# A change to a kernel

A Trainium2 kernel in raw Bass. Each change is traced through the code before it is run; then its result is given, and at the end why.

## The inputs

From the reference program:

~~~python
D_MODEL = 1024
BATCH = 1
SEQ = 256
DEPTH = 4
N_MIXERS = 3
N_A = (DEPTH + 2) // 3
N_B = (DEPTH + 1) // 3
N_C = DEPTH // 3
BLOCK = 128
N_META = 16
PAD = BLOCK - N_META
NEG = -1e30
DEEPNORM_ALPHA = (2.0 * DEPTH) ** 0.25
DEEPNORM_BETA = (8.0 * DEPTH) ** -0.25
LN_EPS = 1e-5
RMS_EPS = 1e-6
FOX_HEADS = 16
FOX_HEAD_DIM = 64
FOX_GATE_BIAS = 4.0
SWA_Q_HEADS = 16
SWA_KV_HEADS = 2
SWA_HEAD_DIM = 64
WINDOW = 128
ROPE_THETA = 500000.0
ROPE_DIM = SWA_HEAD_DIM // 4
MLA_HEADS = 16
MLA_Q_LORA = 384
MLA_KV_LORA = 256
MLA_NOPE = 64
MLA_ROPE = 32
MLA_V = 64
MLA_ROPE_THETA = 10000.0
D_FF = 2816
CONV_W = 3
kernel_name = "hybrid_fox_swa_mla_convffn_trunk"
~~~

The reference program's inputs, by name, type and shape:

~~~text
x: float32 [1, 256, 1024]
meta_tokens: float32 [16, 1024]
ln1_g: float32 [4, 1024]
ln1_b: float32 [4, 1024]
ln2_g: float32 [4, 1024]
ln2_b: float32 [4, 1024]
fox_w_in: float32 [2, 1024, 3088]
fox_b_f: float32 [2, 16]
fox_w_o: float32 [2, 1024, 1024]
swa_w_in: float32 [1, 1024, 1280]
swa_sinks: float32 [1, 16]
swa_w_o: float32 [1, 1024, 1024]
mla_w_a: float32 [1, 1024, 672]
mla_g_q: float32 [1, 384]
mla_g_kv: float32 [1, 256]
mla_w_uq: float32 [1, 384, 1536]
mla_w_ukv: float32 [1, 256, 2048]
mla_w_o: float32 [1, 1024, 1024]
ffn_w_in: float32 [4, 1024, 5632]
ffn_conv_w: float32 [4, 3, 5632]
ffn_conv_b: float32 [4, 5632]
ffn_w_out: float32 [4, 2816, 1024]
~~~

## The kernel

This version passes the check below. Parts that the changes do not touch are left out, as marked.

~~~python
from contextlib import ExitStack
import numpy as np
import concourse.bass as bass
from concourse import mybir
F32 = mybir.dt.float32
F32R = mybir.dt.float32r
ALU = mybir.AluOpType
ACT = mybir.ActivationFunctionType
P = 128
D = 1024
DC = D // P
SEQ = 256
N_META = 16
T = SEQ + N_META
# ... lines 15 to 19 left out
HEADS = 16
HD = 64
ROPE_DIM = HD // 4
WINDOW = 128
Q_LORA, KV_LORA, MLA_ROPE = 384, 256, 32
D_FF = 2816
FC = D_FF // P
FA = 13
SPLIT = (FA + 1) // 2
LAT = 8
UNIT = 8 * P
RING = 4
CENTER_DVE = 5
AHEAD = RING - 1
BANKS = 4
O_LEAD, O_LED = 2, 6
# ... lines 36 to 41 stand in the diff
PCOL = (0, P, 3 * P)
PW = PCOL[2] + T
TAIL = T - 2 * P
PT1, PT2, PTW = T, T + P + TAIL, T + P + 2 * TAIL
KINDS = tuple(("fox", "swa", "mla")[i % 3] for i in range(DEPTH))
K_ROWS = {"fox": HD + 1, "swa": HD, "mla": HD + MLA_ROPE}
SCALE = {"fox": HD ** -0.5, "swa": HD ** -0.5, "mla": (HD + MLA_ROPE) ** -0.5}
class Stage:
    def __init__(self, name, panels, units, body=None, banks=BANKS, shift=0):
# ... lines 51 to 74 stand in the diff
    return Stage(name, [[(3 * j + u, t, k) for u, t, k in one] for j in range(DC)], 3 * DC, 4)
# ... lines 76 to 82 stand in the diff
    u = p = 0
    layers = []
    for kind in KINDS:
        stages = {}
        for s in MIXER[kind] + FFN:
            stages[s.name] = (s, u, p)
            u += s.units
            p += len(s.panels)
        layers.append(stages)
    return layers, u, p
LAYERS, N_UNITS, _ = plan()
NEXT = [s for a, kind in enumerate(KINDS) for s in
# ... lines 95 to 110 left out
CONST, N_CONST = const_columns()
INITS = 8
def build_program(nc, x, weights, consts, out):
    with ExitStack() as ctx:
        def sb(name, shape, dt=F32):
            return ctx.enter_context(nc.sbuf_tensor(name, shape, dt))
        def sem(name):
            return ctx.enter_context(nc.semaphore(name))
        h_all = sb("h", [P, DC + 2, T])
        h, squares = h_all[:, 0:DC], h_all[:, DC:DC + 2]
        h_hi = sb("h_hi", [P, DC, ROW], F32R)[:, :, 0:T]
        h_lo = sb("h_lo", [P, DC, ROW], F32R)[:, :, 0:T]
        hid_hi = sb("hid_hi", [P, FA, ROW], F32R)[:, :, 0:T]
        hid_lo = sb("hid_lo", [P, FA, ROW], F32R)[:, :, 0:T]
        with nc.sbuf_tensor("keys", [P, HEADS, T], F32) as keys:
            pass
        hid2 = sb("hid2", [P, 2, FC - FA, ROW], F32R)[:, :, :, 0:T]
        queries = sb("queries", [P, HEADS, T])
        q_rope = sb("q_rope", [P, 4, T])
        v_tok = sb("v_tok", [P, 3, D])
        raw = [sb(f"raw{s}", [P, UNIT]) for s in range(RING)]
        w_hi = [sb(f"w_hi{s}", [P, UNIT], F32R) for s in range(RING)]
        w_lo = [sb(f"w_lo{s}", [P, UNIT], F32R) for s in range(RING)]
# ... lines 134 to 137 left out
        probs = sb("probs", [P, 4, PW])
        probs_t = sb("probs_t", [P, 2, PTW])
        stats = sb("stats", [P, 2, 2, 3])
        neg_sinks = sb("neg_sinks", [P, HEADS])
        sink_exp = sb("sink_exp", [P, 2, 3])
        rinv = sb("rinv", [P, 2, 3])
        y = sb("y", [P, 4, T])
        gated = sb("gated", [P, T])
# ... lines 146 to 151 stand in the diff
            return cst[0:rows, a:b]
        mean_sq, mean = y[:, 2, :], y[:, 3, :]
        ident, ones = c("ident"), c("ones")
        ln_par = c("ln").rearrange("p (n two k) -> p n two k", two=2, k=DC)
        conv_par = c("conv").rearrange("p (l j w) -> p l j w", l=DEPTH, w=4)
        gate_w = c("gate_w").rearrange("p (n k m) -> p n k m", n=2, k=DC)
        x_view = x.rearrange("k p t -> p k t")
        raw_landed = [sem(f"raw_landed{s}") for s in range(RING)]
        x_landed = [sem(f"x_landed{n}") for n in range(X_PARTS)]
        const_landed, out_stored = sem("const_landed"), sem("out_stored")
        hi_ready, lo_ready, w_used = sem("hi_ready"), sem("lo_ready"), sem("w_used")
        panel_done, bank_free = sem("panel_done"), sem("bank_free")
        init_done = sem("init_done")
        mean_done, mean_squared, mean_copied = sem("mean_done"), sem("mean_squared"), sem("mean_copied")
        sq_mean_done, var_done, std_done = sem("sq_mean_done"), sem("var_done"), sem("std_done")
        sums_added, centered = sem("sums_added"), sem("centered")
        squared, rescaled, norm_hi = sem("squared"), sem("rescaled"), sem("norm_hi")
        affine_done, h_ready, out_ready = sem("affine_done"), sem("h_ready"), sem("out_ready")
        taken, scored, masked = sem("taken"), sem("scored"), sem("masked")
        exped, normed, transposed = sem("exped"), sem("normed"), sem("transposed")
        pt_copied, mixed = sem("pt_copied"), sem("mixed")
        o_hi, o_split = sem("o_hi"), sem("o_split")
        v_turned, v_copied = sem("v_turned"), sem("v_copied")
# ... lines 175 to 182 stand in the diff
        class Own:
            def __init__(self, eng, s):
                self.eng, self.s, self.base, self.k = eng, s, 0, 0
                self.i, self.per, self.looping = 0, 0, False
            def turn(self, i, per, first=0):
                if not self.looping:
                    self.base += self.k
                self.i, self.per, self.k, self.looping = i, per, 0, True
# ... lines 191 to 195 left out
            def link(self, ins):
                ins.then_inc(self.s, 1)
                self.k += 1
                value = self.i * self.per + (self.off + self.k) if self.looping else self.base + self.k
                self.eng.wait_ge(self.s, value)
        def bank(p, n=BANKS):
            return ps[:, p % n, 0:T]
# ... lines 203 to 205 left out
        def v_t(m):
            return q_rope[:, m % 4, :]
# ... lines 208 to 212 left out
        def turns(eng, n, emit, first=0):
# ... lines 214 to 220 left out
        def _(sp):
# ... lines 222 to 228 left out
            def unit(u, s):
                sp.wait_ge(lo_ready, u - (RING - 1))
                src = weights[u] if isinstance(u, int) else weights[bass.ds(u, 1)].rearrange("a p n -> p (a n)")
# ... lines 232 to 243 left out
        def _(pe):
# ... lines 245 to 286 left out
            def gemm(layer, name, rhs, ready=None, after=None, lead=0, straight=False, led=0):
                s, u0, p0 = LAYERS[layer][name]
                t0 = LAST_FROM.get(name, 0) if layer == DEPTH - 1 else 0
                def turn(i):
                    for j in range(s.body):
                        if isinstance(i, int) and i == 0 and j < lead:
                            if j == 0:
                                leading_panels(s, u0, p0, rhs, ready, lead, t0, range(led, DC))
                        else:
                            panel(s, u0, p0, i, j, rhs, ready, t0)
                        if after is not None:
                            after(i, j)
                if straight:
                    for i in range(s.turns):
                        turn(i)
                elif lead:
                    turn(0)
                    turns(pe, s.turns, turn, first=1)
                else:
                    turns(pe, s.turns, turn)
# ... lines 307 to 310 left out
            def from_latent(first):
                return lambda k: (hid_hi[:, LAT + first + k, :], hid_lo[:, LAT + first + k, :])
# ... lines 313 to 317 left out
            def turn_value(m, where):
                b = ps[:, where]
                for ch in (2, 0, 1):
                    a, e = ch * P, min(T, (ch + 1) * P)
                    t = pe.transpose(b[0:e - a, ch * P:(ch + 1) * P], v_t(m)[:, a:e], ident)
                t.then_inc(v_turned, 1)
# ... lines 324 to 365 left out
            def mix(a, kind, m):
                pe.wait_ge(pt_copied, HEADS * a + 2 * m + 2)
                pe.wait_ge(o_split, PAIRS * a + m)
                for n, (t, lo, c0) in enumerate(((0, 0, 0), (1, P, PT1), (2, 2 * P, PT2))):
                    for s in range(2):
                        hn = 2 * m + s
                        col = (hn // 8 if kind == "swa" else hn) * HD
                        ins = pe.matmul(ps[HD * s:HD * s + HD, 6, lo:T], v_tok[:, t, col:col + HD],
                                        probs_t[:, s, c0:c0 + T - lo], start=n == 0, stop=n == 2)
                ins.then_inc(mixed, 1)
# ... lines 376 to 400 left out
            def lead_o(a, kind, ks):
                s, u0, p0 = LAYERS[a]["o"]
                t0 = LAST_FROM["o"] if a == DEPTH - 1 else 0
                leading_panels(s, u0, p0, from_first, lambda k: o_ready(a, kind, k), O_LEAD, t0, ks)
            n_swap = [0]
            n_fox = 0
            for a, kind in enumerate(KINDS):
# ... lines 408 to 462 left out
                elif kind == "swa":
                    perm = c("perm_swa")
                    gemm(a, "vk", from_h, nr, lead=2)
                    sq, uq, pq = LAYERS[a]["q"]
                    pv = LAYERS[a]["vk"][2]
                    first_swap = n_swap[0]
                    def swap(src, done, where=7):
                        pe.wait_ge(bank_free, done)
                        if n_swap[0] >= first_swap + 2:
                            pe.wait_ge(roped, n_swap[0])
                        pe.matmul(ps[:, where, 0:T], perm, src, start=True, stop=True).then_inc(swapped, 1)
                        n_swap[0] += 1
                    base = n_swap[0] + 1
                    for m in range(PAIRS + 2):
                        if m >= 2:
                            pe.wait_ge(roped, base + m - 1)
                            score_pair(a, kind, m - 2)
                        if m == 3:
                            pe.wait_ge(v_copied, n_v[0] + 1)
# ... lines 482 to 490 left out
                        if m == 0:
                            swap(q_rope[:, 0, :], pv + 2, 6)
                            turn_value(1, 4)
                        if m >= 3:
                            mix(a, kind, m - 3)
                        if m >= PAIRS:
                            lead_o(a, kind, (range(3, 4), range(5, O_LED))[m - PAIRS])
                    n_v[0] += 1
# ... lines 499 to 581 stand in the diff
                output(2 * a, "o", from_first, lambda k: o_ready(a, kind, k), after_o, O_LEAD, O_LED)
                gemm(a, "up", from_h, norm_ready(2 * a + 1), lead=3)
                output(2 * a + 1, "down", from_hidden, lambda k: pe.wait_ge(hid_ready, FC * a + k + 1))
        @block.scalar
        def _(act):
            own = Own(act, act_own)
            def split_hi(u):
                u, slot, rounds = u
                act.wait_ge(raw_landed[slot], rounds * 16)
                if not (isinstance(u, int) and u < RING):
                    act.wait_ge(w_used, u - (RING - 1))
                act.activation(w_hi[slot][:], raw[slot][:], ACT.Copy).then_inc(hi_ready, 1)
            def units_of(layer, name, i, j):
                s, u0, _ = LAYERS[layer][name]
                for u in s.new_units(j):
                    first = u0 + u + AHEAD
# ... lines 598 to 602 left out
            def gemm(layer, name, evac=None, links=0, straight=False):
                s, _, p0 = LAYERS[layer][name]
                def turn(i):
                    own.turn(i, links)
                    for j in range(s.body):
                        for u in units_of(layer, name, i, j):
                            split_hi(u)
                        if evac is not None:
                            evac(i, j, i * s.body + (p0 + j))
                if straight:
                    for i in range(s.turns):
                        turn(i)
                else:
                    turns(act, s.turns, turn)
                own.turned(s.turns)
            n_v = [0]
            def copy_value(m, where):
                act.wait_ge(v_turned, n_v[0] + m + 1)
                b = ps[:, where]
                act.activation(v_tok[0:16, 2, m * P:(m + 1) * P], b[0:16, 2 * P:3 * P], ACT.Copy)
                act.activation(v_tok[:, 0:2, m * P:(m + 1) * P],
                               b[:, 0:2 * P].rearrange("p (c n) -> p c n", c=2), ACT.Copy).then_inc(v_copied, 1)
            def exps(a, kind, hn):
# ... lines 626 to 629 left out
                if kind == "swa":
                    a0, _ = CONST["sinks"]
# ... lines 632 to 639 left out
            def copy_turned(a, hn):
                s = hn % 2
                act.wait_ge(transposed, HEADS * a + hn + 1)
                if hn >= 2:
                    act.wait_ge(mixed, PAIRS * a + hn // 2)
                act.activation(probs_t[:, s, 0:PT2], ps[:, 4 + s, 0:PT2], ACT.Copy)
                act.activation(probs_t[0:TAIL, s, PT2:PTW], ps[0:TAIL, 4 + s, PT2:PTW],
                               ACT.Copy).then_inc(pt_copied, 1)
# ... lines 648 to 650 left out
            def split_panel(a, name, j):
                for u in units_of(a, name, 0, j):
                    split_hi(u)
# ... lines 654 to 696 left out
            for a, kind in enumerate(KINDS):
# ... lines 698 to 721 left out
                    def take_q(m):
                        act.wait_ge(panel_done, pq + 2 * m + 1)
                        act.activation(queries[:, m, :], bank(pq + 2 * m, 2), ACT.Copy,
                                       scale=SCALE["fox"]).then_inc(taken, 1)
# ... lines 726 to 750 left out
                elif kind == "swa":
# ... lines 752 to 771 left out
                    n_v[0] += 1
                else:
                    pa = LAYERS[a]["a"][2]
                    g0 = CONST["rms_g"][0]
                    def open_latent(k):
                        act.wait_ge(panel_done, pa + k + 1)
                        if k >= 4:
                            act.wait_ge(lat_sum, k - 3)
# ... lines 780 to 818 stand in the diff
                out_hi(a, PAIRS - 1)
                output(2 * a, "o")
                pu = LAYERS[a]["up"][2]
                def silu(k, slot):
                    act.wait_ge(bank_free, k * 2 + (pu + 1 - 2 * FC * a))
                    act.activation(y[:, 2 * slot, :], y[:, 2 * slot, :], ACT.Silu).then_inc(silu_done, 1)
                def hidden_hi(k, dst):
                    act.wait_ge(gate_mul, k + 1)
                    act.activation(dst, gated[:], ACT.Copy).then_inc(hid_hi_done, 1)
                def up_turn(least):
                    def turn(i):
                        for j in range(4):
# ... lines 831 to 844 left out
                            act.wait_ge(panel_done, i * 4 + (pu + j + 1))
                            act.activation(y[:, j, :], bank(pu + j), ACT.Identity,
                                           scale=col(2), bias=col(3)).then_inc(conv_begun, 1)
# ... lines 848 to 855 left out
        def _(pool):
            own = Own(pool, pool_own)
            pool.memset(dec[:].bitcast(F32), 0.0).then_inc(init_done, 1)
            pool.memset(eps[:, 0:1], LN_EPS).then_inc(init_done, 1)
            pool.memset(eps[:, 1:2], RMS_EPS).then_inc(init_done, 1)
# ... lines 861 to 903 left out
        def _(dve):
            own = Own(dve, dve_own)
            copy = dve.tensor_copy
            def tt(out_, a_, b_, op):
                return dve.tensor_tensor(out_, a_, b_, op)
            def split_lo(u, slot):
                dve.wait_ge(hi_ready, u + 1)
                tt(w_lo[slot][:], raw[slot][:], w_hi[slot][:].bitcast(F32), ALU.subtract).then_inc(lo_ready, 1)
            def split_units(layer, name, i, j):
                s, u0, _ = LAYERS[layer][name]
                for u in s.new_units(j):
                    first = u0 + u + AHEAD
                    if isinstance(i, int) and i * s.body_units + first >= N_UNITS:
                        continue
                    split_lo(i * s.body_units + first, first % RING)
            def gemm(layer, name, evac, links=0, before=None, straight=False, late=None):
                s, u0, p0 = LAYERS[layer][name]
                def turn(i):
                    if links is not None:
                        own.turn(i, links)
                    for j in range(s.body):
# ... lines 925 to 935 left out
                        dve.wait_ge(panel_done, i * s.body + (p0 + j + 1))
# ... lines 937 to 946 left out
            def rope(qn, swap_no, cos, sin, dst, rows=P, where=7):
                tt(y[0:rows, 0, :], qn[0:rows], cos[0:rows], ALU.mult)
                dve.wait_ge(swapped, swap_no)
                own.link(tt(y[0:rows, 1, :], ps[0:rows, where, 0:T], sin[0:rows], ALU.mult))
                return tt(dst, y[0:rows, 0, :], y[0:rows, 1, :], ALU.add)
            def mask_scores(a, kind, hn):
                h0, s = HEADS * a, hn % 2
                mask = c("mask_window" if kind == "swa" else "mask_causal")
                dve.wait_ge(scored, h0 + hn + 1)
                for ch, (lo, hi) in enumerate(CHUNKS):
# ... lines 957 to 963 stand in the diff
            def normalise(a, kind, hn):
                h0, s = HEADS * a, hn % 2
                dve.wait_ge(exped, h0 + hn + 1)
                total = stats[:, s, 1, :]
                if kind == "swa":
                    own.link(tt(rinv[:, s, :], total, sink_exp[:, s, :], ALU.add))
                    total = rinv[:, s, :]
                own.link(dve.reciprocal(rinv[:, s, :], total))
                for ch, (lo, hi) in enumerate(CHUNKS):
                    pr = probs[0:hi - lo, hn % 4, PCOL[ch]:PCOL[ch] + hi]
                    ins = dve.tensor_scalar(pr, pr, rinv[0:hi - lo, s, ch:ch + 1], None, ALU.mult)
                ins.then_inc(normed, 1)
            def out_lo(a, m):
                dve.wait_ge(o_hi, PAIRS * a + m + 1)
                tt(hid_lo[:, m, :], ps[:, 6, 0:T], hid_hi[:, m, :].bitcast(F32), ALU.subtract).then_inc(o_split, 1)
            def output(n, stage):
# ... lines 980 to 989 left out
                def before(i, j):
# ... lines 991 to 997 left out
                def join(i, j, b, pn):
                    k = i * 4 + j
                    dve.scalar_tensor_tensor(h[:, k, :], h[:, k, :], ALPHA, b,
                                             ALU.mult, ALU.add).then_inc(bank_free, 1)
# ... lines 1002 to 1007 left out
                for k in range(CENTER_DVE):
                    ins = tt(h[:, k, :], h[:, k, :], ps[:, 5, 0:T], ALU.subtract)
# ... lines 1010 to 1031 left out
            for a, kind in enumerate(KINDS):
# ... lines 1033 to 1072 left out
                    def take_k(m):
                        dve.wait_ge(panel_done, pq + 2 * m + 2)
                        b = bank(pq + 2 * m + 1, 2)
                        copy(keys[:, m, :], b).then_inc(bank_free, 2)
# ... lines 1077 to 1089 left out
                elif kind == "swa":
                    cos, sin = c("cos_swa"), c("sin_swa")
                    pq = LAYERS[a]["q"][2]
                    def vk_evac(i, j, b, pn):
                        copy(v_t(1) if j == 0 else q_rope[:, 0, :], b).then_inc(bank_free, 1)
                    pv = LAYERS[a]["vk"][2]
                    split_units(a, "vk", 0, 0)
                    for j in range(2):
                        dve.wait_ge(panel_done, pv + j + 1)
                        vk_evac(0, j, bank(pv + j), pv + j)
                    split_units(a, "vk", 0, 1)
                    dve.wait_ge(bank_free, pv + 2)
                    n_swap += 1
                    n_v += 1
                    base = n_swap
                    def rope_keys():
                        own.link(rope(q_rope[:, 0, :], base, cos, sin, q_rope[:, 0, :], where=6))
                        for g in range(2):
                            for r in range(2):
                                ins = copy(keys[64 * r:64 * r + 64, g, :], q_rope[64 * g:64 * g + 64, 0, :])
                        ins.then_inc(roped, 1)
                    def rope_q(m):
                        dve.wait_ge(roped, base + m)
                        qn = queries[:, m, :]
                        rope(qn, base + m + 1, cos, sin, qn).then_inc(roped, 1)
                    for m in range(PAIRS + 2):
# ... lines 1116 to 1125 left out
                        if m < PAIRS:
                            split_units(a, "q", 0, m)
                            dve.wait_ge(panel_done, pq + m + 1)
                            dve.tensor_scalar(queries[:, m, :], bank(pq + m, 2), SCALE["swa"], None,
                                              ALU.mult).then_inc(bank_free, 1)
                            dve.wait_ge(bank_free, pq + m + 1)
                        if m == 0:
                            rope_keys()
                    n_swap += 8
# ... lines 1135 to 1147 stand in the diff
                            return
                        dve.wait_ge(lat_hi, j + 1)
# ... lines 1150 to 1157 stand in the diff
                        dve.wait_ge(swapped, base)
                        tt(scores[0:32, 1, 0:T], ps[0:32, 7, 0:T], sin[0:32], ALU.mult).then_inc(roped, 1)
# ... lines 1160 to 1170 stand in the diff
                        own.link(tt(y[:, 1, :], ps[:, 7, 0:T], sin, ALU.mult))
                        for t in range(4):
# ... lines 1173 to 1226 stand in the diff
                def conv(i, j, b, pn):
                    idx = i * 4 + j
                    par = conv_par[:, a]
                    col = (lambda w: par[:, idx, w:w + 1]) if isinstance(idx, int) else \
                        (lambda w: par[:, bass.ds(idx, 1), w])
                    yj = y[:, j, :]
                    dve.wait_ge(conv_begun, i * 4 + (2 * FC * a + j + 1))
                    own.link(dve.scalar_tensor_tensor(yj[:, 1:T], b[:, 0:T - 1], col(1), yj[:, 1:T],
                                                      ALU.mult, ALU.add))
                    dve.scalar_tensor_tensor(yj[:, 2:T], b[:, 0:T - 2], col(0), yj[:, 2:T],
                                             ALU.mult, ALU.add).then_inc(bank_free, 1)
                gemm(a, "up", conv, links=4)
                output(2 * a + 1, "down")
def panels(w):
    k, n = w.shape
    return w.reshape(k // P, P, n // P, P).transpose(2, 1, 0, 3)
def units(w, per_unit=1):
    a = panels(w)
    n, _, kt, _ = a.shape
    a = a.reshape(n // per_unit, per_unit, P, kt, P).transpose(0, 2, 1, 3, 4).reshape(n // per_unit, P, -1)
    full = np.zeros((a.shape[0], P, UNIT), a.dtype)
    full[:, :, :a.shape[2]] = a
    return full
# ... lines 1250 to 1257 left out
def layer_units(a, kind, inp):
    j = a // 3
    if kind == "fox":
        w = inp["fox_w_in"][j]
        qk = np.stack([units(w[:, :D]), units(w[:, D:2 * D])], 1).reshape(2 * DC, P, UNIT)
        mixer = [units(w[:, 2 * D:3 * D]), qk, units(inp["fox_w_o"][j])]
    elif kind == "swa":
        w = inp["swa_w_in"][j]
        kd = 2 * HD
        mixer = [units(m) for m in (w[:, D + kd:], w[:, D:D + kd], w[:, :D], inp["swa_w_o"][j])]
    else:
        wa = inp["mla_w_a"][j]
        wide = np.zeros((D, 6 * P), wa.dtype)
# ... lines 1271 to 1282 stand in the diff
def rope_tables(dim, theta, period):
    inv = (np.float32(theta) ** (-np.arange(0, dim, 2, dtype=np.float32) / np.float32(dim))).astype(np.float32)
    ang = np.arange(T, dtype=np.float32)[:, None] * inv[None, :]
    cos, sin = np.ones((P, T), np.float32), np.zeros((P, T), np.float32)
    perm = np.zeros((P, P), np.float32)
    half = dim // 2
    for p in range(P):
# ... lines 1290 to 1299 left out
        for ch, (lo, hi) in enumerate(CHUNKS):
# ... lines 1301 to 1305 left out
def const_block(inp):
    block = np.zeros((P, N_CONST), np.float32)
    def put(name, a, rows=P):
        lo, hi = CONST[name]
# ... lines 1310 to 1337 left out
    inp = {k: np.asarray(v) for k, v in inputs.items()}
# ... lines 1339 to 1352 left out
~~~

## The check

Each version is built for the chip and then run in the instruction-level simulator with its race detector on. The run must end, and the outputs must be finite and agree with the reference within bounds. A version can fail by a data race, a semaphore race, a deadlock, NaN or inf, wrong values, a read of memory that it has not written, or a refusal by the build. The simulator fills memory that was never written with NaN and refuses most reads of bytes that still belong to an earlier tile. The race detector takes semaphore waits and drains, with what follows from them, as order. Queue order serves between TensorE's matmuls and transposes, except in the row-tile case below; on another engine it does not order a compute instruction's write after an earlier compute instruction's read, whatever the distance. It also counts as data races, when nothing orders them, two engines on one PSUM bank and 32-partition quadrant, reads included; two matmuls from different row tiles of one tiling mode into one bank and quadrant; and two Pool instructions in which different Q7 cores both read or both write the same 16 partitions, the cores being counted from each operand's start partition. A wait on an engine's compute instruction covers its earlier compute instructions. Most reads of SBUF or PSUM bytes last written under another tensor's name are refused, padding included.

## Change 1, to the kernel above

~~~diff
--- before.py
+++ after.py
@@ -36,6 +36,7 @@
 X_PARTS = 2
 ROW = 288
 PAIRS = HEADS // 2
+ROPED0 = 1 + PAIRS + 1
 CHUNKS = ((0, N_META), (N_META, N_META + P), (N_META + P, T))
 SCOL = (0, 16, 160, 432)
 SW = SCOL[3]
@@ -51,24 +52,21 @@
         self.name, self.panels, self.units, self.banks, self.shift = name, panels, units, banks, shift
         self.body = body or len(panels)
         self.turns = len(panels) // self.body
-        self.body_units = units // self.turns
+        self.body_units = units // max(1, self.turns)
     def new_units(self, j):
         before = {u for p in self.panels[:j] for u, _, _ in p}
         return sorted({u for u, _, _ in self.panels[j]} - before)
 def whole(name, n, body=None, banks=BANKS, shift=0):
     return Stage(name, [[(j, k, k) for k in range(DC)] for j in range(n)], n, body, banks, shift)
-PAIR_TILES = (Q_LORA // P, KV_LORA // P, KV_LORA // P)
-ROPE_AFTER = 2
-RK = Q_LORA // P
+QT, KT = Q_LORA // P, KV_LORA // P
+ROPE_PANELS = 4
+def rope_head(name):
+    return Stage(name, [[(0, r * QT + k, k) for k in range(QT)] for r in range(2)], 1, banks=2)
 def latent_pairs(name):
-    one = [[(sum(PAIR_TILES[:w]) + k, k) for k in range(PAIR_TILES[w])] for w in range(3)]
-    rope = [[(r * RK + k, k) for k in range(RK)] for r in range(2)]
-    groups = [rope] + [one] * ROPE_AFTER + [rope] + [one] * (PAIRS - ROPE_AFTER)
-    return Stage(name, [[(u, t, k) for t, k in p] for u, g in enumerate(groups) for p in g], PAIRS + 2, banks=2)
-def pair_panel_at(m):
-    return 3 * m + (2 if m < ROPE_AFTER else 4)
-def rope_panel_at(r):
-    return r if r < 2 else 3 * ROPE_AFTER + r
+    sizes = [QT] * (ROPE_PANELS - 2) + [QT, KT] * PAIRS
+    first = [sum(sizes[:j]) for j in range(len(sizes))]
+    panels = [[((f + k) // DC, (f + k) % DC, k) for k in range(n)] for f, n in zip(first, sizes)]
+    return Stage(name, panels, -(-sum(sizes) // DC), banks=2)
 DOWN_TILES = (8, 7, 7)
 def down(name):
     one = [(u, t, sum(DOWN_TILES[:u]) + t) for u in range(3) for t in range(DOWN_TILES[u])]
@@ -76,7 +74,7 @@
 MIXER = {
     "fox": [whole("v", 8, 4), whole("qk", 16, banks=2), whole("o", 8, 4)],
     "swa": [whole("vk", 2), whole("q", 8, banks=2), whole("o", 8, 4, shift=2)],
-    "mla": [whole("a", 6), latent_pairs("qkv"), whole("o", 8, 4)],
+    "mla": [whole("a", 6), rope_head("r"), Stage("vt", [], 2, body=1), latent_pairs("qk"), whole("o", 8, 4)],
 }
 FFN = [whole("up", 2 * FC, 4), down("down")]
 def plan():
@@ -146,6 +144,8 @@
         totals = sb("totals", [P, 2, T])
         rstd = sb("rstd", [P, T])
         eps = sb("eps", [P, 4])
+        lat_col = sb("lat_col", [P, 2, 3])
+        q_scale = sb("q_scale", [P, 3])
         ps = ctx.enter_context(nc.psum_tensor("ps", [P, 8, 512], F32))
         def c(name, rows=P):
             a, b = CONST[name]
@@ -175,8 +175,9 @@
         gate_done, gate_act, decay_done = sem("gate_done"), sem("gate_act"), sem("decay_done")
         swapped, roped, rope_key = sem("swapped"), sem("roped"), sem("rope_key")
         key_roped = sem("key_roped")
-        lat_sq, lat_sum, lat_std, lat_hi = (
-            sem(n) for n in ("lat_sq", "lat_sum", "lat_std", "lat_hi"))
+        lat_sq, lat_sum, lat_std, lat_hi, lat_scale = (
+            sem(n) for n in ("lat_sq", "lat_sum", "lat_std", "lat_hi", "lat_scale"))
+        vt_done, vt_copied, q_taken = (sem(n) for n in ("vt_done", "vt_copied", "q_taken"))
         conv_begun, silu_done, gate_mul, hid_hi_done, hid_ready = (
             sem(n) for n in ("conv_begun", "silu_done", "gate_mul", "hid_hi_done", "hid_ready"))
         dve_own, act_own, pool_own = sem("dve_own"), sem("act_own"), sem("pool_own")
@@ -499,83 +500,94 @@
                 else:
                     perm = c("perm_mla")
                     pa = LAYERS[a]["a"][2]
-                    sq, uq, pq = LAYERS[a]["qkv"]
+                    sr, ur, pr = LAYERS[a]["r"]
+                    _, uv, _ = LAYERS[a]["vt"]
+                    sq, uq, pq = LAYERS[a]["qk"]
                     def sum_squares(ks):
+                        is_q = ks[0] == 0
                         for k in ks:
                             pe.wait_ge(lat_sq, k + 1)
-                            pe.matmul(ps[:, 5 if k < 3 else 6, 0:T], ones, y[:, k % 4, :],
-                                      start=k in (0, 3), stop=k in (2, 4)).then_inc(lat_sum, 1)
-                    def swap(src, done):
-                        pe.wait_ge(bank_free, done)
+                            if not is_q:
+                                pe.matmul(ps[:, 6, 0:T], ones, y[:, k % 4, :], start=k == ks[0], stop=k == ks[-1])
+                        cols = ((0, P), (N_META, N_META + P), (N_META + P, T)) if is_q else \
+                            ((0, P), (P, 2 * P), (2 * P, T))
+                        for n, (lo, hi) in enumerate(cols):
+                            for k in ks:
+                                ins = pe.matmul(ps[0:hi - lo, 5 if is_q else 4, n:n + 1], y[:, k % 4, lo:hi],
+                                                ones[:, 0:1], start=k == ks[0], stop=k == ks[-1])
+                        ins.then_inc(lat_sum, len(ks))
+                    def swap(src):
                         pe.wait_ge(roped, n_swap[0])
                         pe.matmul(ps[:, 7, 0:T], perm, src, start=True, stop=True).then_inc(swapped, 1)
                         n_swap[0] += 1
                     def after_a(i, j):
                         if j == 3:
-                            sum_squares(range(3))
+                            sum_squares(range(QT))
                         if j == 5:
-                            sum_squares((3, 4))
-                    def latent_panel(j, first):
-                        panel(sq, uq, pq, 0, j, from_latent(first), None, 0)
+                            sum_squares(range(QT, QT + KT))
                     def swap_rope(r):
-                        if r >= 2:
-                            pe.wait_ge(v_copied, n_v[0] + r - 1)
-                        swap(y[:, 2 + r % 2, :], pq + rope_panel_at(r) + 1)
+                        pe.wait_ge(bank_free, pr + r + 1)
+                        swap(y[:, 2 + r % 2, :])
+                    def value_panel(n):
+                        chunk, half = n // 2, n % 2
+                        lo, hi = chunk * P, min(T, (chunk + 1) * P)
+                        if n >= 2:
+                            pe.wait_ge(vt_copied, n - 1)
+                        out_ = ps[0:hi - lo, 2 + n % 2]
+                        for k in range(KT):
+                            slot = (uv + k) % RING
+                            if n == 0:
+                                pe.wait_ge(lo_ready, uv + k + 1)
+                            whi, wlo = (w[slot][:, half * 512:half * 512 + 512] for w in (w_hi, w_lo))
+                            xhi, xlo = (x[:, LAT + QT + k, lo:hi] for x in (hid_hi, hid_lo))
+                            m = pe.matmul(out_, xhi, whi, start=k == 0, stop=False)
+                            if n == 0 and k == 0:
+                                m.then_inc(w_used, 1)
+                            pe.matmul(out_, xlo, whi, start=False, stop=False)
+                            m = pe.matmul(out_, xhi, wlo, start=False, stop=k == KT - 1)
+                            if n == 5 and k == 0:
+                                m.then_inc(w_used, 1)
+                        m.then_inc(vt_done, 1)
                     base = n_swap[0]
                     gemm(a, "a", from_h, nr, after=after_a, lead=3)
-                    pe.wait_ge(bank_free, pa + 3)
-                    latent_panel(0, 0)
-                    swap(gated[:], pa + 6)
-                    latent_panel(1, 0)
-                    pe.wait_ge(bank_free, pa + 5)
+                    pe.wait_ge(bank_free, pa + 4)
+                    panel(sr, ur, pr, 0, 0, from_latent(0), None, 0)
+                    panel(sr, ur, pr, 0, 1, from_latent(0), None, 0)
+                    pe.wait_ge(bank_free, pa + 6)
+                    swap(gated[:])
+                    for n in range(6):
+                        value_panel(n)
+                        if n in (1, 3):
+                            swap_rope(n // 2)
+                    for r in range(2):
+                        panel(sq, uq, pq, 0, r, from_latent(0), None, 0)
                     for m in range(PAIRS + 1):
-                        p = pair_panel_at(m)
-                        if m == 0:
-                            latent_panel(p, 0)
-                            swap_rope(0)
-                        elif m < PAIRS:
-                            latent_panel(p, 0)
+                        p = pq + 2 + 2 * m
+                        if m >= 3:
+                            mix(a, kind, m - 3)
                         if m == 1:
-                            pe.wait_ge(roped, base + 2)
                             pe.wait_ge(rope_key, 1)
+                            pe.wait_ge(vt_copied, 6)
+                            swap_rope(2)
                         if m == 3:
-                            pe.wait_ge(roped, base + 3)
-                        if m == 5:
-                            pe.wait_ge(roped, base + 4)
-                        if m == 7:
-                            pe.wait_ge(roped, base + 5)
+                            swap_rope(3)
                         if m:
-                            pe.wait_ge(bank_free, pq + pair_panel_at(m - 1) + 2)
+                            pe.wait_ge(roped, base + 2 + (m - 1) // 2)
+                            pe.wait_ge(q_taken, m)
+                            pe.wait_ge(bank_free, p)
                             score(a, kind, 2 * m - 2)
                             score(a, kind, 2 * m - 1)
+                        if m < PAIRS:
+                            panel(sq, uq, pq, 0, 2 + 2 * m, from_latent(0), None, 0)
                         if m >= 2:
                             turn(a, 2 * m - 4)
                             turn(a, 2 * m - 3)
                         if m < PAIRS:
-                            latent_panel(p + 1, 3)
-                            latent_panel(p + 2, 3)
-                        if m == 0:
-                            swap_rope(1)
-                        if m == ROPE_AFTER - 1:
-                            latent_panel(rope_panel_at(2), 0)
-                            latent_panel(rope_panel_at(3), 0)
-                        if m == ROPE_AFTER:
-                            swap_rope(2)
-                        if m == ROPE_AFTER + 1:
-                            swap_rope(3)
-                        if m:
-                            pe.wait_ge(bank_free, pq + pair_panel_at(m - 1) + 3)
-                            pe.wait_ge(roped, n_swap[0])
-                            if m >= 2:
-                                pe.wait_ge(v_copied, n_v[0] + m - 1)
-                            turn_value(m - 1, 7)
+                            panel(sq, uq, pq, 0, 3 + 2 * m, from_latent(QT), None, 0)
                         if m == PAIRS:
                             lead_o(a, kind, range(0, 5))
-                        if m >= 2:
                             mix(a, kind, m - 2)
-                    n_v[0] += 8
-                    pe.wait_ge(v_copied, n_v[0])
-                    lead_o(a, kind, range(5, O_LED))
+                            lead_o(a, kind, range(5, O_LED))
                 def after_o(i, j):
                     if i * 4 + j == O_LEAD - 1:
                         pe.wait_ge(masked, HEADS * (a + 1))
@@ -780,39 +792,76 @@
                         act.activation(y[:, k % 4, :], bank(pa + k), ACT.Square).then_inc(lat_sq, 1)
                         act.activation(hid_hi[:, LAT + k, :], bank(pa + k), ACT.Identity,
                                        scale=cst[:, g0 + k:g0 + k + 1]).then_inc(lat_hi, 1)
-                    def latent_root(n):
-                        act.wait_ge(lat_sum, (3, 5)[n])
+                    def latent_root(dst, src, n):
                         over = (SCALE["mla"] ** -2, 1.0)[n]
-                        act.activation(squares[:, n, :], ps[:, 5 + n, 0:T], ACT.Sqrt,
-                                       scale=float(D) / (Q_LORA, KV_LORA)[n] * over,
-                                       bias=eps[:, (3, 1)[n]:(4, 2)[n]]).then_inc(lat_std, 1)
+                        rows = dst.shape[0]
+                        return act.activation(dst, src, ACT.Sqrt, scale=float(D) / (Q_LORA, KV_LORA)[n] * over,
+                                              bias=eps[0:rows, (3, 1)[n]:(4, 2)[n]])
                     def after_a(i, j, pn):
                         if j < 5:
                             open_latent(j)
                         if j < 4:
                             affine(2 * a - 1, (2 * j, 2 * j + 1))
-                        if j == 4:
-                            latent_root(0)
                     gemm(a, "a", after_a)
-                    split_panel(a, "qkv", 0)
-                    latent_root(1)
+                    act.wait_ge(lat_sum, QT + KT)
+                    latent_root(lat_col[:, 1, 0:2], ps[:, 4, 0:2], 1)
+                    latent_root(lat_col[0:N_META, 1, 2:3], ps[0:N_META, 4, 2:3], 1)
+                    latent_root(lat_col[:, 0, :], ps[:, 5, 0:3], 0).then_inc(lat_std, 1)
+                    latent_root(squares[:, 1, :], ps[:, 6, 0:T], 1).then_inc(lat_std, 1)
+                    def split_unit(u):
+                        split_hi((u, u % RING, u // RING + 1))
+                    sr, ur, pr = LAYERS[a]["r"]
+                    _, uv, _ = LAYERS[a]["vt"]
+                    sq, _, pq = LAYERS[a]["qk"]
+                    def take_r(r):
+                        p = pr + r
+                        act.wait_ge(panel_done, p + 1)
+                        if r >= 2:
+                            act.wait_ge(roped, ROPED0 + r)
+                        act.activation(y[:, 2 + r % 2, :], bank(p, 2), ACT.Copy).then_inc(bank_free, 1)
+                    def copy_vt(n):
+                        chunk, half = n // 2, n % 2
+                        rows = min(T, (chunk + 1) * P) - chunk * P
+                        act.wait_ge(vt_done, n + 1)
+                        if n == 0:
+                            act.wait_ge(lat_scale, 1)
+                        act.activation(v_tok[0:rows, chunk, half * 512:half * 512 + 512], ps[0:rows, 2 + n % 2],
+                                       ACT.Copy, scale=lat_col[0:rows, 1, chunk:chunk + 1]).then_inc(vt_copied, 1)
+                    def take_q(m):
+                        p = pq + 2 + 2 * m
+                        act.wait_ge(panel_done, p + 1)
+                        for s in range(2):
+                            ins = act.activation(queries[0:HD, 2 * m + s, :], bank(p, 2)[HD * s:HD * s + HD], ACT.Copy)
+                        ins.then_inc(q_taken, 1)
+                    for r in range(2):
+                        take_r(r)
+                    split_unit(ur + AHEAD)
+                    for n in range(6):
+                        copy_vt(n)
+                        if n == 0:
+                            split_unit(uv + AHEAD)
+                    split_unit(uv + 1 + AHEAD)
+                    for r in range(2):
+                        split_panel(a, "qk", r)
+                        take_r(2 + r)
                     for m in range(PAIRS + 1):
                         if m >= 3:
                             out_hi(a, m - 3)
-                        if m < PAIRS:
-                            split_panel(a, "qkv", pair_panel_at(m))
                         if m:
                             exps(a, kind, 2 * m - 2)
-                        if m >= 2:
+                        if m < PAIRS:
+                            take_q(m)
+                            split_panel(a, "qk", 2 + 2 * m)
+                        if m == PAIRS:
                             copy_turned(a, 2 * m - 4)
                             copy_turned(a, 2 * m - 3)
                         if m:
                             exps(a, kind, 2 * m - 1)
-                        if m == ROPE_AFTER - 1:
-                            split_panel(a, "qkv", rope_panel_at(2))
-                        if m:
-                            copy_value(m - 1, 7)
-                    n_v[0] += 8
+                        if m < PAIRS:
+                            split_panel(a, "qk", 3 + 2 * m)
+                        if 2 <= m < PAIRS:
+                            copy_turned(a, 2 * m - 4)
+                            copy_turned(a, 2 * m - 3)
                 out_hi(a, PAIRS - 2)
                 copy_turned(a, HEADS - 2)
                 copy_turned(a, HEADS - 1)
@@ -957,7 +1006,7 @@
                     r, cols = hi - lo, slice(SCOL[ch], SCOL[ch + 1])
                     ins = dve.tensor_tensor_reduce(
                         out=scores[0:r, s, cols], in0=ps[0:r, 2 + s, cols],
-                        in1=mask[0:r, cols], scale=-1.0,
+                        in1=mask[0:r, cols], scale=q_scale[0:r, ch:ch + 1] if kind == "mla" else -1.0,
                         scalar=neg_sinks[0:r, hn:hn + 1] if kind == "swa" else 3.0e38, op0=ALU.add, op1=ALU.min,
                         accum_out=stats[0:r, s, 0, ch:ch + 1])
                 ins.then_inc(masked, 1)
@@ -1135,13 +1184,10 @@
                 else:
                     cos, sin = c("cos_mla"), c("sin_mla")
                     g0 = CONST["rms_g"][0]
-                    sq, _, pq = LAYERS[a]["qkv"]
-                    def latent_rstd(n):
-                        dve.wait_ge(lat_std, n + 1)
-                        own.link(dve.reciprocal(squares[:, n, :], squares[:, n, :]))
-                    def before_a(i, j):
-                        if j == 5:
-                            latent_rstd(0)
+                    sr, ur, pr = LAYERS[a]["r"]
+                    _, uv, _ = LAYERS[a]["vt"]
+                    sq, _, pq = LAYERS[a]["qk"]
+                    kv_rstd = squares[:, 1, :]
                     def close_latent(i, j, b, pn):
                         if j == 5:
                             copy(gated[:], b).then_inc(bank_free, 1)
@@ -1150,8 +1196,14 @@
                         dve.scalar_tensor_tensor(hid_lo[:, LAT + j, :], b, cst[:, g0 + j:g0 + j + 1],
                                                  hid_hi[:, LAT + j, :].bitcast(F32), ALU.mult,
                                                  ALU.subtract).then_inc(bank_free, 1)
-                    q_rstd, kv_rstd = squares[:, 0, :], squares[:, 1, :]
-                    gemm(a, "a", close_latent, links=None, before=before_a, straight=True)
+                    def split_unit(u):
+                        split_lo(u, u % RING)
+                    def scales():
+                        dve.wait_ge(lat_std, 1)
+                        dve.reciprocal(lat_col[0:N_META, 1, 2:3], lat_col[0:N_META, 1, 2:3])
+                        dve.reciprocal(lat_col[:, 1, 0:2], lat_col[:, 1, 0:2]).then_inc(lat_scale, 1)
+                        own.link(dve.reciprocal(q_scale[:], lat_col[:, 0, :]))
+                        own.link(dve.tensor_scalar(q_scale[:], q_scale[:], -1.0, None, ALU.mult))
                     def rope_key_rows():
                         dve.wait_ge(bank_free, LAYERS[a]["a"][2] + 6)
                         own.link(tt(scores[0:32, 0, 0:T], gated[0:32, :], cos[0:32], ALU.mult))
@@ -1160,11 +1212,9 @@
                         dve.wait_ge(roped, base)
                         tt(scores[0:32, 0, 0:T], scores[0:32, 0, 0:T], scores[0:32, 1, 0:T],
                            ALU.add).then_inc(key_roped, 1)
-                    def take_r(m):
-                        dve.wait_ge(panel_done, pq + rope_panel_at(m) + 1)
-                        tt(y[:, 2 + m % 2, :], bank(pq + rope_panel_at(m), 2), q_rstd, ALU.mult).then_inc(bank_free, 1)
                     def rope_r(m):
-                        dve.wait_ge(bank_free, pq + rope_panel_at(m) + 1)
+                        dve.wait_ge(bank_free, pr + m + 1)
+                        dve.wait_ge(lat_sum, QT + KT)
                         dve.wait_ge(roped, base + m)
                         tt(y[:, 0, :], y[:, 2 + m % 2, :], cos, ALU.mult)
                         dve.wait_ge(swapped, base + m + 1)
@@ -1173,54 +1223,43 @@
                             r = slice(32 * t, 32 * t + 32)
                             ins = tt(queries[64:96, 4 * m + t, :], y[r, 0, :], y[r, 1, :], ALU.add)
                         ins.then_inc(roped, 1)
+                    def take_k(m):
+                        p = pq + 3 + 2 * m
+                        dve.wait_ge(panel_done, p + 1)
+                        b = bank(p, 2)
+                        tt(keys[0:64, 2 * m, :], b[0:64], kv_rstd[0:64], ALU.mult)
+                        tt(keys[0:64, 2 * m + 1, :], b[64:128], kv_rstd[64:128], ALU.mult).then_inc(bank_free, 2)
+                    gemm(a, "a", close_latent, links=None, straight=True)
                     n_swap += 1
                     base = n_swap
-                    split_units(a, "qkv", 0, 0)
-                    take_r(0)
+                    assert base == ROPED0
+                    scales()
                     rope_key_rows()
-                    latent_rstd(1)
-                    take_r(1)
-                    def take(m, which):
-                        j = pair_panel_at(m) + which
-                        dve.wait_ge(panel_done, pq + j + 1)
-                        b = bank(pq + j, 2)
-                        if which == 2:
-                            if m >= 4:
-                                dve.wait_ge(v_turned, n_v + m - 3)
-                            tt(v_t(m), b, kv_rstd, ALU.mult).then_inc(bank_free, 1)
-                            return
-                        dst, by = ((queries, q_rstd), (keys, kv_rstd))[which]
-                        tt(dst[0:64, 2 * m, :], b[0:64], by[0:64], ALU.mult)
-                        tt(dst[0:64, 2 * m + 1, :], b[64:128], by[64:128], ALU.mult).then_inc(bank_free, 1)
+                    split_unit(ur + AHEAD)
+                    rope_r(0)
+                    split_unit(uv + AHEAD)
+                    dve.wait_ge(lat_std, 2)
+                    own.link(dve.reciprocal(kv_rstd, kv_rstd))
+                    rope_r(1)
+                    split_unit(uv + 1 + AHEAD)
+                    for r in range(2):
+                        split_units(a, "qk", 0, r)
                     for m in range(PAIRS + 1):
                         if m >= 3:
                             out_lo(a, m - 3)
-                        if m < PAIRS:
-                            take(m, 0)
-                        if m == 0:
-                            rope_r(0)
                         if m:
                             mask_scores(a, kind, 2 * m - 2)
                             mask_scores(a, kind, 2 * m - 1)
                         if m < PAIRS:
-                            take(m, 1)
-                            split_units(a, "qkv", 0, pair_panel_at(m))
-                            take(m, 2)
-                        if m == 0:
-                            rope_r(1)
-                        if m == ROPE_AFTER - 1:
-                            take_r(2)
-                            split_units(a, "qkv", 0, rope_panel_at(2))
-                            take_r(3)
+                            split_units(a, "qk", 0, 2 + 2 * m)
+                            take_k(m)
+                            split_units(a, "qk", 0, 3 + 2 * m)
                         if m:
                             normalise(a, kind, 2 * m - 2)
                             normalise(a, kind, 2 * m - 1)
-                        if m == ROPE_AFTER:
-                            rope_r(2)
-                        if m == ROPE_AFTER + 1:
-                            rope_r(3)
+                        if m in (2, 4):
+                            rope_r(1 + m // 2)
                     n_swap += 4
-                    n_v += 8
                 out_lo(a, PAIRS - 2)
                 out_lo(a, PAIRS - 1)
                 output(2 * a, "o")
@@ -1271,12 +1310,16 @@
         wide[:, :wa.shape[1]] = wa
         uq = inp["mla_w_uq"][j].reshape(Q_LORA, HEADS, HD + MLA_ROPE)
         ukv = inp["mla_w_ukv"][j].reshape(KV_LORA, HEADS, 2 * HD)
-        tiles = np.concatenate([panels(uq[:, :, :HD].reshape(Q_LORA, D)), panels(ukv[:, :, :HD].reshape(KV_LORA, D)),
-                                panels(ukv[:, :, HD:].reshape(KV_LORA, D))], 2)
-        pairs = np.zeros((PAIRS, P, UNIT), wa.dtype)
-        pairs[:, :, :sum(PAIR_TILES) * P] = tiles.reshape(PAIRS, P, -1)
-        rope = units(uq[:, :, HD:].reshape(Q_LORA, HEADS * MLA_ROPE), 2)
-        mixer = [units(wide), rope[:1], pairs[:ROPE_AFTER], rope[1:], pairs[ROPE_AFTER:], units(inp["mla_w_o"][j])]
+        rope = panels(uq[:, :, HD:].reshape(Q_LORA, HEADS * MLA_ROPE))
+        queries, keys = panels(uq[:, :, :HD].reshape(Q_LORA, D)), panels(ukv[:, :, :HD].reshape(KV_LORA, D))
+        tiles = [rope[r][:, k] for r in range(2, ROPE_PANELS) for k in range(QT)]
+        for m in range(PAIRS):
+            tiles += [queries[m][:, k] for k in range(QT)] + [keys[m][:, k] for k in range(KT)]
+        tiles += [np.zeros((P, P), wa.dtype)] * (-len(tiles) % DC)
+        qk = np.stack(tiles).reshape(-1, DC, P, P).transpose(0, 2, 1, 3).reshape(-1, P, UNIT)
+        values = np.ascontiguousarray(ukv[:, :, HD:].reshape(KT, P, D))
+        mixer = [units(wide), units(uq[:, :, HD:].reshape(Q_LORA, HEADS * MLA_ROPE), 2)[:1], values, qk,
+                 units(inp["mla_w_o"][j])]
     up = units(inp["ffn_w_in"][a])
     up = np.stack([up[:FC], up[FC:]], 1).reshape(2 * FC, P, UNIT)
     return mixer + [up, down_units(inp["ffn_w_out"][a])]
~~~

### Trace

1. The diff, hunk by hunk.
   - `ROPED0 = 1 + PAIRS + 1` is 10.
   - `body_units` is guarded for an empty stage. `latent_pairs` becomes 2 rope panels plus 8 pairs of (3, 2) tiles. `rope_head` has 2 panels and `vt` has 2 units with no panels.
   - New buffers are `lat_col` and `q_scale`. New semaphores are `lat_scale`, `vt_done`, `vt_copied` and `q_taken`.
   - PE: column sums go to banks 4 and 5, and the kv sum to bank 6. Value panels use banks 2 and 3, swaps bank 7, q/k panels banks 0 and 1.
   - ACT: roots, `take_r`, `copy_vt`, `take_q`, and new loop order.
   - DVE: the mask scale comes from `q_scale`; `scales`, `rope_r` and `take_k` are new or altered, in a new loop order.
   - Host: the weights are repacked.

2. Panel numbers. Fox has 8+16+8+44+8 = 84 panels and swa has 2+8+8+44+8 = 70. So `a` starts at `pa` = 154, `r` at `pr` = 160, `qk` at `pq` = 162, and `o` at 180. Modulo 4, 180 gives 0, as did the old 188. In `bank_free`, four `take_r` add 4 and eight `take_k` add 16, which equals 20 panels. The totals agree.

3. Units. The `qk` tiles number 2·3 + 8·5 = 46, hence 6 units. The host pads 46 to 48, which gives 6 arrays of 8 tiles. The host order is wide, rope[:1], values (2), qk, o, and this matches MIXER. The layout closes.

4. Value panels. Each reads `w_hi[slot][:, half*512:...]` of a 1024-wide unit into 512 fp32, one bank. Rows are 128, 128 and 16. `vt_copied >= n - 1` before panel n covers the copy of panel n-2 from the same bank. Both latent chunks run inside one start/stop group. `w_used` gains one at n = 0 and one at n = 5, two for two units. The exact convention in `panel` is left out.

5. Statistics. `lat_sum` gains 3, then 2. ACT waits for 5 before the roots. `open_latent(4)` waits for 1 and gets 3. `lat_col[0:16, 1, 2]` is written by its own root, and `copy_vt` on chunk 2 reads only 16 rows. `lat_col[:, 0, :]` comes from bank 5 columns 0 to 2, all 128 rows, because the q column ranges are each 128 wide. No unwritten read here.

6. First question about order: can `bank_free` be met by the wrong increments? PE waits for `pa + 4` = 158, issues panels 160 and 161, then waits for `pa + 6` = 160 before `swap(gated[:])`. ACT's `take_r(0)` and `take_r(1)` add to `bank_free` after `panel_done` 161 and 162. DVE's `close_latent(4)` and `(5)` add the other two. ACT waits on `lat_sum`, which comes from PE after the `a` panels, so nothing printed orders ACT's increments after DVE's last ones. The wait inside `panel` is left out; if it asks for no more than the explicit 158, the value 160 can be reached by ACT's increments with `gated` not yet copied. This is a possible semaphore race and stays open.

7. Now the new wait in `take_r`: `if r >= 2: act.wait_ge(roped, ROPED0 + r)`. So `take_r(2)` needs `roped` 12 and `take_r(3)` needs 13. Who supplies them?
   - In swa, `rope_keys` brings `roped` to 1 and eight `rope_q` bring it to 9. DVE's `n_swap` is then 9.
   - In mla, `n_swap += 1` gives base 10, so `assert base == ROPED0` holds.
   - `rope_key_rows` increments once and then waits for `roped` >= 10.
   - `rope_r(m)` waits for `roped` >= 10 + m and increments at its end: `rope_r(0)` gives 11, `rope_r(1)` gives 12, `rope_r(2)` gives 13.
   PE agrees: its base is 9 and its score wait is `base + 2 + (m-1)//2`, 11 for the heads of `rope_r(0)`.

8. `take_r(2)`: 12 arrives from `rope_r(1)`. That needs `bank_free` 162 from `take_r(1)`, `swapped` 12 from `swap_rope(1)` after value panel 3, and `lat_std` 2 ahead of it. ACT supplies `copy_vt` before `take_r(2)`, so PE passes value panels 0 to 5. DVE's `split_unit(ur+3)` and `split_unit(uv+3)` have their ACT halves before `take_r(2)`. It proceeds.

9. `take_r(3)`: the value 13 comes only from `rope_r(2)`. DVE calls it inside the loop by `if m in (2, 4): rope_r(1 + m // 2)`, at m = 2. Before that DVE must run m = 0 and m = 1. At m = 1 it calls `mask_scores(a, kind, 0)`, which waits for `scored` h0 + 1.

10. PE issues `score(a, kind, 0)` at m = 1 after `pe.wait_ge(q_taken, m)`, so `q_taken` must be 1. The only increment is in ACT's `take_q(0)`, inside ACT's main loop, which follows `for r in range(2): split_panel(a, "qk", r); take_r(2 + r)`. ACT is an in-order queue and its wait is on its own stream. So `take_r(3)` waits for `rope_r(2)`, behind `mask_scores` of head 0, behind `score`, behind `q_taken` 1, behind `take_r(3)`.

11. Can another increment bring `roped` to 13? Other mla increments are in `rope_key_rows` and `rope_r` only. `swap_rope(2)` on PE also stands at m = 1 and increments `swapped`, not `roped`. DVE's `take_k(0)` waits for the K panel 165 on bank 1, whose earlier holder 163 is released by this same `take_r(3)`. That is a second tie into the cycle.

12. Is 13 perhaps the necessary value? `take_r(3)` overwrites `y[:, 3]`, last read by `swap_rope(1)` and `rope_r(1)`, which end at 12. The wait exceeds the need by one full `rope_r`, and by steps 9 to 11 it cannot be met where it stands.

13. Remaining places. `take_k` reads `b[64:128]` with `kv_rstd[64:128]`, same quadrant. `q_scale` is linked by DVE's own semaphore before use. PE's bank 4 and 5 column sums finish before the later transposes. Nothing there is met earlier with certainty.

14. Forecast. Two candidates remain: the `bank_free` overlap of step 6, which depends on an unprinted wait and on schedule, and the cycle of steps 9 to 11, which holds on every schedule because counts and program order fix it. The cycle ranks first: ACT should stop at `take_r(3)` with `roped` at 12, PE at `q_taken` or the K panel, and DVE behind them.

Verdict before the run: it deadlocks (chance of passing: 4 in 100).

### Result

The version failed with a semaphore race.

~~~text
SemaphoreRace: Activation (I-9244) increments semaphore 112:bank_free from 160 to 161 and is not ordered after PE (I-3993)'s wait for it >= 160, which can be met by DVE (I-12708) (incremented it to 160) and also by this update: on hardware the wait may pass after either.
~~~

## Trying a fix

Step 6 found it: Activation's I-9244, likely `take_r(0)`, takes `bank_free` to 161 unordered after DVE's I-12708 and PE's wait for 160. Activation can first await DVE's 160. Step 12's excess wait in `take_r` is lowered by one too.

~~~diff
--- before.py
+++ after.py
@@ -818,5 +818,5 @@
                         act.wait_ge(panel_done, p + 1)
                         if r >= 2:
-                            act.wait_ge(roped, ROPED0 + r)
+                            act.wait_ge(roped, ROPED0 + r - 1)
                         act.activation(y[:, 2 + r % 2, :], bank(p, 2), ACT.Copy).then_inc(bank_free, 1)
                     def copy_vt(n):
@@ -834,4 +834,5 @@
                             ins = act.activation(queries[0:HD, 2 * m + s, :], bank(p, 2)[HD * s:HD * s + HD], ACT.Copy)
                         ins.then_inc(q_taken, 1)
+                    act.wait_ge(bank_free, pr)
                     for r in range(2):
                         take_r(r)
~~~

Activation's 161 now follows DVE's increments up to 160, so it cannot satisfy a wait for 160 early. `close_latent(5)` needs nothing later from Activation, so the new wait ends. `take_r(2)` and `take_r(3)` then need `roped` 11 and 12, from `rope_r(0)` and `rope_r(1)`, both ahead of DVE's main loop, and after the last reads of those `y` rows. The left-out waits in `panel` remain the main risk, with any later fault hidden so far. Chance of passing: 77 in 100.

The patched version passed the check.

The run shows both edits pass together; neither was run alone, and the patched version was not run on a chip. The wait cures the race: ACT adds nothing before DVE's 160. It gives up starting `take_r(0)` while `gated` is still being copied. Activation needs no wait of its own for this order: PE could instead wait for `pa + 6` before panel 160, and `take_r(0)` would follow through `panel_done`, but panel 160 would then no longer be issued early. The message names no lines: the count 161 fits `take_r(0)`, and the printed `pa + 6` is a wait for 160, but the left-out `panel` could hold another.

## Why change 1 failed

For a wait for at least a count, an increment that it did not count is safe when ordered after the wait or after the increments that it counted; `take_r(0)` was ordered after neither. Before the change DVE ran both `close_latent` and `take_r`, so one stream ordered them.

The second rule is that an in-order engine must not wait for a value whose supplier needs that engine's later work; `take_r(3)` did.

A chip could be harmed as well (not run): unless the left-out waits in `panel` or the left-out place of `split_lo` in DVE's `gemm` prevent it, `swap` could read `gated` before or during its copy, and value panels could follow into banks 2 and 3, where `close_latent(4)` and `close_latent(5)` may still read. The Trainium skill's overview says engines synchronise only through semaphores.

The trace in hindsight. Step 6 found the reported fault, down to the value 160 and the uncopied `gated`, but left it open on the wait inside `panel`. Step 14 then ranked it below the cycle because it "depends on an unprinted wait and on schedule". The check needs no bad schedule: one missing order is enough, and the observed order was the harmless one. Position also decided it: `take_r(0)` runs before `take_r(3)`, so the race is met before any hang. The explicit `pa + 4` before the `r` panels and `pa + 6` only after them showed that, by these two waits alone, those panels can be issued with two DVE increments outstanding.

The cycle of steps 9 to 11 holds in the printed code, but no run shows it. The patched version does not have it: for `take_r(3)`, `ROPED0 + r - 1` asks for 12, supplied by `rope_r(1)`, as step 12's reckoning of the need implies.

To carry over. When a change puts an increment of a shared counting semaphore on another engine, check for each wait that does not count it that it is ordered after that wait, or after the increments that the wait counts. When two faults stand, rank them by which instruction the run reaches first, since a missing order is reported even on a harmless schedule.
